# A change to a kernel

A Trainium2 kernel in Tile for eight cores. Each change is traced through the code before it is run; then its result is given, and at the end why.

## The inputs

From the reference program:

~~~python
D_MODEL = 2048
BATCH = 1
SEQ = 256
DEPTH = 1
DEC_BATCH = 1
DEC_SEQ = 512
PAST_LEN = 128
H_A = 8
DK_A = 128
DV_A = 128
W_A = H_A * DV_A
CONV_DIM = 2 * H_A * DK_A + H_A * DV_A
KCONV = 5
CHUNK = 64
H_B = 8
Q_LORA = 1536
KV_LORA = 512
D_NOPE = 128
D_ROPE = 64
DV_B = 128
W_B = H_B * DV_B
Q_BLOCK = 128
ROPE_THETA = 10000.0
EPS = 1e-6
IN_SPLITS = (CONV_DIM, W_A, H_A, H_A, H_A, H_A, Q_LORA, KV_LORA, D_ROPE, W_B, D_MODEL, D_MODEL)
N_IN = sum(IN_SPLITS)
kernel_name = 'hybrid_gdn_mla_gated_encoder'
_drawn_inputs = setup_float32
def setup_float32(seed: int = 0) -> dict:
    key = jax.random.key(0)
    ks = jax.random.split(key, 24)
    nrm = lambda k, shape, fan: jax.random.normal(k, shape, jnp.float32) * (fan ** -0.5)
    gain = lambda k, shape: 1.0 + 0.02 * jax.random.normal(k, shape, jnp.float32)
    def dt_bias(k):
        dt = jnp.exp(jax.random.uniform(k, (DEPTH, H_A), jnp.float32) * (math.log(0.1) - math.log(0.001)) + math.log(0.001))
        return dt + jnp.log(-jnp.expm1(-dt))
    def a_log(k):
        return jnp.log(jax.random.uniform(k, (DEPTH, H_A), jnp.float32, 1.0, 16.0))
    return {
        'x_prompt': jax.random.normal(ks[0], (BATCH, SEQ, D_MODEL), jnp.float32),
        'x_sample': jax.random.normal(ks[1], (DEC_BATCH, DEC_SEQ, D_MODEL), jnp.float32),
        'norm_in': gain(ks[2], (DEPTH, D_MODEL)),
        'w_in': nrm(ks[3], (DEPTH, D_MODEL, N_IN), D_MODEL),
        'conv_w': nrm(ks[4], (DEPTH, KCONV, CONV_DIM), KCONV),
        'a_log_f': a_log(ks[5]),
        'dt_bias_f': dt_bias(ks[6]),
        'a_log_b': a_log(ks[7]),
        'dt_bias_b': dt_bias(ks[8]),
        'o_norm_a': gain(ks[9], (DEPTH, DV_A)),
        'q_a_norm': gain(ks[10], (DEPTH, Q_LORA)),
        'w_q_b': nrm(ks[11], (DEPTH, Q_LORA, H_B * (D_NOPE + D_ROPE)), Q_LORA),
        'kv_a_norm': gain(ks[12], (DEPTH, KV_LORA)),
        'w_kv_b': nrm(ks[13], (DEPTH, KV_LORA, H_B * (D_NOPE + DV_B)), KV_LORA),
        'w_pa': nrm(ks[14], (DEPTH, W_A, D_MODEL), W_A),
        'w_pb': nrm(ks[15], (DEPTH, W_B, D_MODEL), W_B),
        'w_out': nrm(ks[16], (DEPTH, D_MODEL, D_MODEL), D_MODEL),
        'norm_f': gain(ks[17], (D_MODEL,)),
    }
def setup_float32(seed=0):
    import zlib
    import numpy as np
    out = dict(_drawn_inputs(seed))
    spreads = {}
    factors = {'norm_in': 5.514, 'o_norm_a': 28.193, 'q_a_norm': 8.0, 'kv_a_norm': 8.0, 'norm_f': 7.974}
    for name, (base, spread) in spreads.items():
        noise = np.random.default_rng([zlib.crc32(name.encode()), seed]).standard_normal(out[name].shape)
        drawn = base * np.exp(spread * noise) if base else spread * noise
        out[name] = __import__('jax').numpy.asarray(drawn.astype(out[name].dtype))
    for name, factor in factors.items():
        out[name] = (out[name] * factor).astype(out[name].dtype)
    return out
def setup_inputs():
    return {k: jnp.asarray(v).astype(jnp.bfloat16) for k, v in setup_float32(0).items()}
~~~

## The kernel

This version passes the check below. Parts that the changes do not touch are left out, as marked.

~~~python
from contextlib import ExitStack
import ml_dtypes
import numpy as np
from concourse import bass, mybir
from concourse.libnrt import PhysicalAddress, get_dma_mask_from_physical, logical_to_physical_core_id
BF = mybir.dt.bfloat16
F32 = mybir.dt.float32
AF = mybir.ActivationFunctionType
ALU = mybir.AluOpType
AX = mybir.AxisListType.X
ET = mybir.EngineType
GROUP = [list(range(8))]
EPS = 1e-6
NT = 6
ALL = ("core_a", "core_b", "hbm")
SEGS = ((0, 256), (256, 512))
def input_shard_spec():
    return {
        "w_q_b": (None, None, ALL),
        "w_kv_b": (None, None, ALL),
        "w_pa": (None, None, ALL),
        "w_pb": (None, None, ALL),
# ... lines 23 to 35 left out
        same = (j // (2 * b)) == (c // (2 * b))
# ... lines 37 to 45 left out
def kernel(tc, ins, outs):
    nc = tc.nc
    with ExitStack() as es:
        pid = nc.partition_id()
        R = es.enter_context(tc.sbuf_pool(name="R", bufs=1))
        C = es.enter_context(tc.sbuf_pool(name="c", bufs=1))
        W = es.enter_context(tc.sbuf_pool(name="wk", bufs=1))
        RO = es.enter_context(tc.sbuf_pool(name="rot", bufs=2))
        PS = es.enter_context(tc.psum_pool(name="ps", bufs=3))
        es.enter_context(tc.manual_schedule(engines={ET.PE, ET.Activation, ET.DVE, ET.SP}))
        _body(tc, nc, ins, outs, pid, R, C, W, RO, PS)
def _body(tc, nc, ins, outs, pid, R, C, W, RO, PS):
# ... lines 58 to 65 left out
    V, S, G, T, SY = nc.vector, nc.scalar, nc.gpsimd, nc.tensor, nc.sync
    K = 1024
    def psum(tag, shape, dt=F32, bufs=3):
        return PS.tile(shape, dt, tag=tag, name=tag, bufs=bufs)
    zer = C.tile([128, 512], BF, name="zer")
    G.memset(zer[:], 0.0)
    xs = R.tile([96, 2048], BF, offset=68 * K, name="xs")
    SY.dma_start(out=xs[0:32, :], in_=ins["x_prompt"][0, bass.ds(pid * 32, 32), :])
    SY.dma_start(out=xs[32:96, :], in_=ins["x_sample"][0, bass.ds(pid * 64, 64), :])
    cbt = C.tile([128, 128 + 1792 + 512], BF, name="cbt")
    SY.dma_start(out=cbt[:, 0:128], in_=cb_d[:, 0:128])
    ginb = C.tile([128, 16], BF, name="ginb")
    SY.dma_start(out=ginb[:], in_=ins["norm_in"].rearrange("o (k p) -> p (o k)", p=128))
    ident = cbt[:, 0:128]
    lv = cbt[:, 128:1920].rearrange("p (l d c) -> p l d c", l=7, d=2)
    trib = cbt[:, 1920:2176].rearrange("p (d c) -> p d c", d=2)
    mneg = cbt[:, 2176:2432].rearrange("p (d c) -> p d c", d=2)
    gin = C.tile([128, 16], F32, name="gin")
    def load_w(slot, off, cols=128):
        wt = R.tile([128, 16, cols], BF, offset=(24 + 4 * slot) * K, name=f"w{off}")
        SY.dma_start(out=wt[:], in_=w_in[:, bass.ds(pid * cols + off, cols)].rearrange("(k p) c -> p k c", p=128))
        return wt
    O_A, O_Q, O_R, O_GA, O_GB, O_MA, O_MB = 4096, 4128, 6176, 3072, 6240, 7264, 9312
    wk = load_w(0, 1024)
    ones = C.tile([128, 128], BF, name="ones")
    G.memset(ones[:], 1.0)
    onesf = C.tile([128, 128], F32, name="onesf")
# ... lines 93 to 95 left out
    for s in range(3):
        rw = [R.tile([128, n + 4], BF, offset=108 * K + s * 1600 + sg * 544, name=f"raw{s}{sg}") for sg, (_, n) in enumerate(SEGS)]
        for sg, (_, n) in enumerate(SEGS):
            G.memset(rw[sg][:, 0:2], 0.0)
            G.memset(rw[sg][:, n + 2:n + 4], 0.0)
        raws.append(rw)
    xg = [R.tile([128, 8, 4, 96], BF, offset=6 * K * j, name=f"xg{j}") for j in range(4)]
    ss = C.tile([96, 2], F32, name="ss")
    rs = C.tile([96, 1], F32, name="rs")
    def xn(sg, k):
        return xg[k // 4][:, :, k % 4, 0:32] if sg == 0 else xg[k // 4][:, :, k % 4, 32:96]
    mhalf = C.tile([128, 16], F32, name="mhalf")
    G.memset(mhalf[:], -0.5)
    def rsqrt(out, in_, bias):
        if bias:
            G.tensor_scalar(out=out, in0=in_, scalar1=bias, scalar2=1.0, op0=ALU.add, op1=ALU.mult)
            in_ = out
        n = int(np.prod(out.shape[1:]))
        mh = mhalf[0:out.shape[0], 0:n]
        if len(out.shape) == 3:
            mh = mh.rearrange("p (a b) -> p a b", a=out.shape[1])
        G.tensor_tensor(out=out, in0=in_, in1=mh, op=ALU.pow)
    R2048 = float(np.sqrt(2048.0))
    warm = C.tile([128, 1], F32, name="warm")
    S.activation(out=warm[:], in_=zer[:, 0:1], func=AF.Exp)
    junk = [R.tile([96, 1024], BF, offset=(60 + 2 * j) * K, name=f"junk{j}") for j in range(2)]
    S.activation(out=junk[0][:], in_=xs[:, 0:1024], func=AF.Square, scale=1.0 / R2048, accum_out=ss[:, 0:1])
    V.tensor_tensor_reduce(out=junk[1][:], in0=xs[:, 1024:2048], in1=xs[:, 1024:2048], scale=1.0 / 2048, scalar=0.0,
                           op0=ALU.mult, op1=ALU.add, accum_out=ss[:, 1:2])
    V.scalar_tensor_tensor(out=rs[:], in0=ss[:, 0:1], scalar=EPS, in1=ss[:, 1:2], op0=ALU.add, op1=ALU.add)
    rsqrt(rs[:], rs[:], 0.0)
    V.tensor_copy(out=gin[:], in_=ginb[:])
    xsend = [R.tile([128, 4, 96], BF, offset=64 * K + 768 * j, name=f"xsend{j}") for j in range(4)]
    with tc.collective(replica_groups=GROUP, shared_outs=[x[:] for x in xg], sems=4) as cc:
        def xscale(j):
            V.tensor_scalar(out=xs[:, j * 512:(j + 1) * 512], in0=xs[:, j * 512:(j + 1) * 512], scalar1=rs[:], scalar2=None, op0=ALU.mult)
        pts = {}
        def xtr(j):
            pts[j] = psum("gd", [128, 4, 96], BF)
            for kk in range(4):
                T.transpose(pts[j][:, kk, :], xs[:, (4 * j + kk) * 128:(4 * j + kk + 1) * 128], ident[0:96, 0:96])
# ... lines 137 to 139 left out
        for j in range(4):
# ... lines 141 to 143 left out
            for kk in range(2):
                k = 4 * j + kk
                S.activation(out=xsend[j][:, kk, :], in_=pt[:, kk, :], func=AF.Copy, scale=gin[:, k:k + 1])
            V.tensor_tensor(out=xsend[j][:, 2:4, :], in0=pt[:, 2:4, :],
                            in1=gin[:, 4 * j + 2:4 * j + 4].unsqueeze(2).broadcast_to((128, 2, 96)), op=ALU.mult)
            if j < 2:
                xscale(j + 2)
            if j == 3:
                gate = R.tile([128, 2], BF, offset=28 * K, name="gate")
                V.tensor_copy(out=gate[:], in_=xsend[3][:, 2, 0:2])
            inc = cc.remote_dma_broadcast_einops(xg[j][:].rearrange("p r k t -> p r (k t)"), xsend[j][:].rearrange("p k t -> p (k t)"),
                                                 remote_sem=cc.sems[j], repeat="R p f -> S p R f")
            cc.wait_inc(cc.sems[j], inc, acquire=[xg[j][:]])
    wq_a = R.tile([128, 16, 128], BF, offset=28 * K, name="wq_a")
    for h in range(2):
        SY.dma_start(out=wq_a[:, 8 * h:8 * h + 8, :],
                     in_=w_in[h * 1024:h * 1024 + 1024, bass.ds(pid * 128, 128)].rearrange("(k p) c -> p k c", p=128))
    cw = C.tile([128, 3, 5], BF, name="cw")
    cwf = C.tile([128, 3, 5], F32, name="cwf")
    for s in (1, 0, 2):
        SY.dma_start(out=cw[:, s, :], in_=ins["conv_w"][0][:, bass.ds(pid * 128 + s * 1024, 128)].rearrange("k c -> c k"))
    wabr = C.tile([128, 16, 96], BF, name="wabr")
    SY.dma_start(out=wabr[:, :, 0:64], in_=w_in[:, O_R:O_R + 64].rearrange("(k p) c -> p k c", p=128))
    SY.dma_start(out=wabr[:, :, 64:96], in_=w_in[:, O_A:O_A + 32].rearrange("(k p) c -> p k c", p=128))
    wv = load_w(2, 2048)
    wlat = load_w(3, O_Q, 256)
    SY.dma_start(out=cbt[:, 128:], in_=cb_d[:, 128:])
    cft = C.tile([128, 640], F32, name="cft")
    SY.dma_start(out=cft[:], in_=cf_d[:, :])
    tri = cft[:, 0:256].rearrange("p (d c) -> p d c", d=2)
    cs = cft[:, 256:640].rearrange("p (a t c) -> p a t c", a=2, t=NT)
    hp = C.tile([128, 4], F32, name="hp")
    hpb = C.tile([128, 4], BF, name="hpb")
    for n, k in enumerate(("a_log_f", "a_log_b", "dt_bias_f", "dt_bias_b")):
        SY.dma_start(out=hpb[:, n:n + 1], in_=ins[k].broadcast_to((128, 1)))
    onab = C.tile([128, 1], BF, name="onab")
    SY.dma_start(out=onab[:], in_=ins["o_norm_a"].rearrange("o p -> p o"))
    lgain = C.tile([128, 16], BF, name="lgain")
    SY.dma_start(out=lgain[:, 0:12], in_=ins["q_a_norm"].rearrange("o (k p) -> p (o k)", p=128))
    SY.dma_start(out=lgain[:, 12:16], in_=ins["kv_a_norm"].rearrange("o (k p) -> p (o k)", p=128))
    lg2 = C.tile([128, 2], F32, name="lg2")
    def project(wt, evac, c0=0, segs=(0, 1)):
        for sg in segs:
            n = SEGS[sg][1]
            pp = psum("acc", [128, n])
            for k in range(16):
                T.matmul(pp[:], lhsT=wt[:, k, c0:c0 + 128], rhs=xn(sg, k), start=(k == 0), stop=(k == 15))
                if k % 4 == 3:
                    if k == 15:
                        evac(pp, sg)
                    yield 4 * n / 1950.0
    def run(gen):
        for _ in gen:
            pass
    chan = [W.tile([128, 768], BF, name=f"ch{s}") for s in range(3)]
    caccs = {}
    def ev_conv(s):
        def ev(pp, sg):
            t0, n = SEGS[sg]
            raw = raws[s][sg]
            S.activation(out=raw[:, 2:n + 2], in_=pp[:], func=AF.Copy)
            if sg == 0:
                caccs[s] = R.tile([128, 768], F32, offset=(105 if s == 0 else 102) * K, name=f"cacc{s}")
            acc = caccs[s]
            V.tensor_scalar(out=acc[:, t0:t0 + n], in0=raw[:, 0:n], scalar1=cwf[:, s, 0:1], scalar2=None, op0=ALU.mult)
            for k in range(1, 5):
                V.scalar_tensor_tensor(out=acc[:, t0:t0 + n], in0=raw[:, k:k + n], scalar=cwf[:, s, k:k + 1],
                                       in1=acc[:, t0:t0 + n], op0=ALU.mult, op1=ALU.add)
        return ev
    def silu(s):
        acc = caccs[s]
        th = RO.tile([128, 768], BF, name="th", bufs=1)
        S.activation(out=th[:], in_=acc[:], func=AF.Tanh, scale=0.5)
        V.scalar_tensor_tensor(out=chan[s][:], in0=th[:], scalar=1.0, in1=acc[:], op0=ALU.add, op1=ALU.mult)
    ktok = W.tile([128, NT, 128], BF, name="ktok")
    qtok = W.tile([128, NT, 128], BF, name="qtok")
    vtok = W.tile([128, NT, 128], BF, name="vtok")
    kT = W.tile([128, 768], BF, name="kT")
    qT = W.tile([128, 768], BF, name="qT")
    def l2_a(s):
        sq = RO.tile([128, 768], BF, name="sq")
        V.tensor_tensor(out=sq[:], in0=chan[s][:], in1=chan[s][:], op=ALU.mult)
        return sq
    def l2_b(s, sq):
        pp = psum("gd", [128, NT])
        for t in range(NT):
            T.matmul(pp[:, t:t + 1], lhsT=sq[:, t * 128:(t + 1) * 128], rhs=ones[:, 0:1], start=True, stop=True)
        nss = W.tile([128, NT], F32, name=f"nss{s}")
        nrs = W.tile([128, NT], F32, name=f"nrs{s}")
        m = 128.0 if s == 0 else 1.0
        V.tensor_scalar(out=nss[:], in0=pp[:], scalar1=m, scalar2=4 * EPS * m, op0=ALU.mult, op1=ALU.add)
        rsqrt(nrs[:], nss[:], 0.0)
        pt = psum("gd", [128, NT, 128], BF)
        for t in range(NT):
            T.transpose(pt[:, t, :], chan[s][:, t * 128:(t + 1) * 128], ident)
        return pt, nrs
    def l2_c(s, pt, nrs):
        V.tensor_tensor(out=(qtok, ktok)[s][:], in0=pt[:], in1=nrs[:].unsqueeze(2).broadcast_to((128, NT, 128)), op=ALU.mult)
    def l2_d(s):
        src, dst = (qtok, ktok)[s], (qT, kT)[s]
        pt = psum("gd", [128, 768], BF)
        for t in range(NT):
            T.transpose(pt[:, t * 128:(t + 1) * 128], src[:, t, :], ident)
        S.activation(out=dst[:], in_=pt[:], func=AF.Copy)
    acc4 = {sg: psum("acc", [128, n]) for sg, (_, n) in enumerate(SEGS)}
    V.tensor_copy(out=cwf[:], in_=cw[:])
    for j in range(4):
# ... lines 251 to 255 left out
    LW = 2 * 768 + 24
    lat_t = {}
    sg_t = [W.tile([128, 768], BF, name=f"sg{i}") for i in range(2)]
    gm = [W.tile([128, 768], BF, name=f"gm{m}") for m in range(4)]
    tail = {}
    def allgather(dst, src, pat="R p f -> S p R f"):
        with tc.collective(replica_groups=GROUP, shared_outs=[dst], sems=1) as cc:
            (recv,) = cc.sems
            inc = cc.remote_dma_broadcast_einops(dst, src, remote_sem=recv, repeat=pat)
            cc.wait_inc(recv, inc, acquire=[dst])
    def f_lat():
        lsendf = R.tile([128, LW // 2], F32, offset=96 * K, name="lsend")
        lsend = lsendf[:].bitcast(BF)
        sqs = [RO.tile([128, 768], BF, name="sq") for m in range(2)]
        for m in range(2):
            def ev(pp, sg, m=m):
                t0, n = SEGS[sg]
                V.tensor_scalar(out=lsend[:, m * 768 + t0:m * 768 + t0 + n], in0=pp[:], scalar1=lg2[:, m:m + 1], scalar2=None, op0=ALU.mult)
                S.activation(out=sqs[m][:, t0:t0 + n], in_=pp[:], func=AF.Square)
            yield from project(wlat, ev, c0=m * 128)
        yield 0.5
        st = psum("acc", [128, NT, 2])
# ... lines 278 to 280 left out
        V.tensor_copy(out=lsendf[:, 768:LW // 2], in_=st[:].rearrange("p t m -> p (t m)"))
        latgf = R.tile([128, 8, LW // 2], F32, offset=56 * K, name="latg")
# ... lines 283 to 286 left out
    def f_gates():
        wgm.append(load_w(2, O_MB, 256))
        for i, wt in enumerate((wga, wgb)):
            def ev(pp, sg, i=i):
                t0, n = SEGS[sg]
                th = RO.tile([128, 512], BF, name="thg")
                S.activation(out=th[:, 0:n], in_=pp[:], func=AF.Tanh, scale=0.5)
                V.scalar_tensor_tensor(out=sg_t[i][:, t0:t0 + n], in0=th[:, 0:n], scalar=1.0, in1=pp[:], op0=ALU.add, op1=ALU.mult)
            yield from project(wt, ev)
            if i == 0:
                V.tensor_scalar(out=sg_t[0][:], in0=sg_t[0][:], scalar1=ona[:], scalar2=None, op0=ALU.mult)
    def f_gm():
        wgm.append(load_w(0, O_MA, 256))
        for m in range(4):
            def ev(pp, sg, m=m):
                t0, n = SEGS[sg]
                S.activation(out=gm[m][:, t0:t0 + n], in_=pp[:], func=AF.Tanh, scale=0.5)
                V.tensor_scalar(out=gm[m][:, t0:t0 + n], in0=gm[m][:, t0:t0 + n], scalar1=0.5, scalar2=0.5, op0=ALU.mult, op1=ALU.add)
            yield from project(wgm[m // 2], ev, c0=(m % 2) * 128)
    att = {}
    def att_head():
# ... lines 308 to 310 left out
        lss = W.tile([128, 2, NT], F32, name="lss")
        l2 = W.tile([128, 2, 12], F32, name="l2")
        V.tensor_reduce(out=l2[:, 0, :], in_=lst[:, 0:6, :].rearrange("p r f -> p f r"), axis=AX, op=ALU.add)
        V.tensor_reduce(out=l2[:, 1, :], in_=lst[:, 6:8, :].rearrange("p r f -> p f r"), axis=AX, op=ALU.add)
        V.tensor_reduce(out=lss[:].rearrange("p a t -> p (a t)"), in_=l2[:].rearrange("p a (t m) -> p (a t) m", m=2), axis=AX, op=ALU.add)
        lrs = W.tile([128, 2, NT], F32, name="lrs")
        V.tensor_scalar(out=lss[:, 0, :], in0=lss[:, 0, :], scalar1=1.0 / 1536, scalar2=None, op0=ALU.mult)
        V.tensor_scalar(out=lss[:, 1, :], in0=lss[:, 1, :], scalar1=1.0 / 512, scalar2=None, op0=ALU.mult)
        rsqrt(lrs[:], lss[:], EPS)
        att["lrs"], att["latg"] = lrs, latg
    def f_proj():
        lrs, latg = att["lrs"], att["latg"]
        def lat(j, t):
            return latg[:, j // 2, (j % 2) * 768 + t * 128:(j % 2) * 768 + (t + 1) * 128]
        qt = R.tile([128, NT, 256], BF, offset=87 * K, name="qt")
        kt = R.tile([128, NT, 256], BF, offset=90 * K, name="kt")
        vt = R.tile([128, NT, 128], BF, offset=93 * K, name="vt")
        G.memset(qt[:, :, 192:256], 0.0)
        G.memset(kt[:, :, 192:256], 0.0)
        qpe = R.tile([128, NT, 64], F32, offset=96768, name="qpe")
        for t in range(NT):
            pk = psum("acc", [128, 256])
            for j in range(4):
                T.matmul(pk[:], lhsT=lat(12 + j, t), rhs=wkv[:, j, :], start=(j == 0), stop=(j == 3))
            S.activation(out=kt[:, t, 0:128], in_=pk[:, 0:128], func=AF.Copy, scale=lrs[:, 1, t:t + 1])
            V.tensor_scalar(out=vt[:, t, :], in0=pk[:, 128:256], scalar1=lrs[:, 1, t:t + 1], scalar2=None, op0=ALU.mult)
            yield 0.55
            pq = psum("acc", [128, 192])
            for j in range(12):
                T.matmul(pq[:], lhsT=lat(j, t), rhs=wq[:, j, :], start=(j == 0), stop=(j == 11))
                if j == 5:
                    yield 0.6
            S.activation(out=qt[:, t, 0:128], in_=pq[:, 0:128], func=AF.Copy, scale=lrs[:, 0, t:t + 1])
            V.tensor_scalar(out=qpe[:, t, :], in0=pq[:, 128:192], scalar1=lrs[:, 0, t:t + 1], scalar2=None, op0=ALU.mult)
            yield 0.6
        wp = {}
        for nm in ("w_pb", "w_pa"):
            wp[nm] = R.tile([128, 8, 256], BF, offset=(56 + 4 * len(wp)) * K, name=nm)
            SY.dma_start(out=wp[nm][:], in_=ins[nm][0].rearrange("(k p) c -> p k c", p=128))
        wo = R.tile([128, 16, 256], BF, offset=64 * K, name="wo")
        SY.dma_start(out=wo[:], in_=ins["w_out"][0].rearrange("(k p) c -> p k c", p=128))
        gf = W.tile([128, 256], BF, name="gf")
        SY.dma_start(out=gf[:], in_=ins["norm_f"].rearrange("(o c) -> o c", o=1).broadcast_to((128, 256)))
        tail.update(wp=wp, wo=wo, gf=gf)
        yield 0.01
        for src, dst in ((abr[:, :, 0:64], kt), (qpe, qt)):
            t1, t2 = src[:, :, 0:32], src[:, :, 32:64]
            a = RO.tile([128, NT, 32], F32, name="ra", bufs=1)
            b = RO.tile([128, NT, 32], F32, name="rb", bufs=1)
            G.tensor_tensor(out=a[:], in0=t1, in1=cs[:, 0], op=ALU.mult)
            G.tensor_tensor(out=b[:], in0=t2, in1=cs[:, 1], op=ALU.mult)
            G.tensor_tensor(out=dst[:, :, 128:160], in0=a[:], in1=b[:], op=ALU.subtract)
            a2 = RO.tile([128, NT, 32], F32, name="ra2", bufs=1)
            b2 = RO.tile([128, NT, 32], F32, name="rb2", bufs=1)
            e2 = G if dst is kt else V
            e2.tensor_tensor(out=a2[:], in0=t1, in1=cs[:, 1], op=ALU.mult)
            e2.tensor_tensor(out=b2[:], in0=t2, in1=cs[:, 0], op=ALU.mult)
            e2.tensor_tensor(out=dst[:, :, 160:192], in0=a2[:], in1=b2[:], op=ALU.add)
        tr = {}
        for n, (nm, src, c0) in enumerate((("k", kt, 0), ("kp", kt, 128), ("q", qt, 0), ("qp", qt, 128))):
            pt = psum("acc", [128, 768], BF)
            for t in range(NT):
                T.transpose(pt[:, t * 128:(t + 1) * 128], src[:, t, c0:c0 + 128], ident)
            dst = R.tile([128, 768], BF, offset=96 * K + 1536 * n, name=f"T{nm}")
            if n % 2 == 0:
                V.tensor_copy(out=dst[:], in_=pt[:])
            else:
                S.activation(out=dst[:], in_=pt[:], func=AF.Copy)
            tr[nm] = dst
            yield 0.45
        att.update(tr=tr, vt=vt)
    def f_soft():
        tr, vt = att["tr"], att["vt"]
        ob = W.tile([128, 768], BF, name="ob")
        sc = float(192 ** -0.5)
        st = {}
        def scores(t):
            k0, nk = (0, 2) if t < 2 else (2, 4)
            ksl = slice(k0 * 128, (k0 + nk) * 128)
            qsl = slice(t * 128, (t + 1) * 128)
# ... lines 391 to 393 left out
            mx = RO.tile([128, 1], F32, name="mx")
            V.reduce_max(out=mx[:], in_=pp[:], axis=AX)
            V.tensor_scalar(out=mx[:], in0=mx[:], scalar1=-sc, scalar2=None, op0=ALU.mult)
            pb = RO.tile([128, 512], BF, name="pb")
            sm = RO.tile([128, 1], F32, name="sm")
            S.activation(out=pb[:, 0:nk * 128], in_=pp[:], func=AF.Exp, scale=sc, bias=mx[:], accum_out=sm[:])
            V.reciprocal(out=sm[:], in_=sm[:])
            V.tensor_scalar(out=pb[:, 0:nk * 128], in0=pb[:, 0:nk * 128], scalar1=sm[:], scalar2=None, op0=ALU.mult)
            st[t] = (k0, nk, pb)
        def ptrans(t):
            k0, nk, pb = st[t]
            pt = psum("acc", [128, nk * 128], BF)
            for k in range(nk):
                T.transpose(pt[:, k * 128:(k + 1) * 128], pb[:, k * 128:(k + 1) * 128], ident)
            pT = RO.tile([128, 512], BF, name="pT")
            S.activation(out=pT[:, 0:nk * 128], in_=pt[:], func=AF.Copy)
            st[t] = (k0, nk, pT)
        def pv(t):
            k0, nk, pT = st[t]
            qsl = slice(t * 128, (t + 1) * 128)
            po = psum("acc", [128, 128])
            for k in range(nk):
                T.matmul(po[:], lhsT=vt[:, k0 + k, :], rhs=pT[:, k * 128:(k + 1) * 128], start=(k == 0), stop=(k == nk - 1))
            V.scalar_tensor_tensor(out=ob[:, qsl], in0=po[:], scalar=0.5, in1=sg_t[1][:, qsl], op0=ALU.mult, op1=ALU.mult)
# ... lines 418 to 427 left out
        obg = R.tile([128, 8, 768], BF, offset=80 * K + 512, name="obg")
        allgather(obg[:], ob[:])
        tail["obg"] = obg
    def f_mix(a, m, ratio):
        debt = 0.0
        for c in a:
            yield c
            debt += c * ratio
            while debt > 0:
                c = next(m, None)
                if c is None:
                    break
                debt -= c
                yield c
    def chain():
        yield from f_lat()
        yield from f_gates()
        att_head()
        g = f_gm()
        for _ in range(3):
            yield next(g)
        yield from f_mix(f_proj(), g, 0.15)
        yield from f_mix(f_soft(), g, 1.5)
        yield from g
    filler = chain()
    fstate = [0.0]
    def fill(us):
        fstate[0] += us
        while fstate[0] > 0:
            c = next(filler, None)
            if c is None:
                fstate[0] = 0.0
                return
            fstate[0] -= c
    wga = load_w(0, O_GA)
    def stepped(gen, at):
        for i, _ in enumerate(gen):
            if i in at:
                at[i]()
    sq, nt = {}, {}
    def silu_sq(s):
        silu(s)
        sq[s] = l2_a(s)
    asend = R.tile([96, 100], F32, offset=72 * K, name="asend")
    G.memset(asend[:, 64:68], 0.0)
    def abr_own():
        pp = psum("acc", [96, 96])
        for k in range(16):
            T.matmul(pp[:], lhsT=xsend[k // 4][:, k % 4, :], rhs=wabr[:, k, :], start=(k == 0), stop=(k == 15))
        S.activation(out=asend[:, 0:64], in_=pp[:, 0:64], func=AF.Copy)
        S.activation(out=asend[:, 68:100], in_=pp[:, 64:96], func=AF.Copy)
    stepped(project(wq_a, ev_conv(0)), {5: lambda: silu_sq(1), 6: abr_own})
    araw = R.tile([96, 8, 100], F32, offset=73 * K, name="araw")
    allgather(araw[:], asend[:])
    G.tensor_copy(out=araw[:, :, 64:68], in_=araw[:, :, 68:100].rearrange("p r (f h) -> p r f h", f=4)[:, :, :, bass.ds(pidg, 1)].rearrange("p r f o -> p r (f o)"))
    abr = W.tile([128, NT, 68], F32, name="abr")
    for a in range(4):
        SY.dma_start(out=abr[32 * a:32 * a + 32, 0:2, :], in_=araw[0:32, a:8:4, 0:68])
    for a in range(2):
        SY.dma_start(out=abr[64 * a:64 * a + 64, 2:6, :], in_=araw[32:96, a:8:2, 0:68])
    stepped(project(wv, ev_conv(2)), {6: lambda: nt.update(k=l2_b(1, sq[1])), 7: lambda: silu_sq(0)})
    V.tensor_copy(out=lg2[:], in_=lgain[:, bass.ds(pid * 2, 2)])
    fill(1.6)
    l2_c(1, *nt["k"])
    wgb = load_w(1, O_GB)
    wq = R.tile([128, 12, 192], BF, offset=80 * K + 512, name="wq")
    SY.dma_start(out=wq[:], in_=ins["w_q_b"][0].rearrange("(k p) c -> p k c", p=128))
    wkv = R.tile([128, 4, 256], BF, offset=85 * K, name="wkv")
    SY.dma_start(out=wkv[:], in_=ins["w_kv_b"][0].rearrange("(k p) c -> p k c", p=128))
    V.tensor_copy(out=hp[:], in_=hpb[:])
    ona = C.tile([128, 1], F32, name="ona")
    V.tensor_scalar(out=ona[:], in0=onab[:], scalar1=0.5, scalar2=None, op0=ALU.mult)
    fill(3.5)
    nt["q"] = l2_b(0, sq[0])
    l2_d(1)
    beta = W.tile([128, 2, NT], F32, name="beta")
    S.activation(out=beta[:], in_=abr[:, :, 66:68].rearrange("p t d -> p d t"), func=AF.Tanh, scale=0.5)
    V.tensor_scalar(out=beta[:], in0=beta[:], scalar1=0.5, scalar2=0.5, op0=ALU.mult, op1=ALU.add)
    xgt = W.tile([128, 2, NT], F32, name="xgt")
    sp = W.tile([128, 2, NT], F32, name="sp")
    for d in range(2):
        V.tensor_scalar(out=xgt[:, d, :], in0=abr[:, :, 64 + d], scalar1=hp[:, 2 + d:3 + d], scalar2=None, op0=ALU.add)
    nal = W.tile([128, 2], F32, name="nal")
    S.activation(out=nal[:], in_=hp[:, 0:2], func=AF.Exp)
    S.activation(out=sp[:], in_=xgt[:], func=AF.Abs)
    S.activation(out=sp[:], in_=sp[:], func=AF.Exp, scale=-1.0)
    S.activation(out=sp[:], in_=sp[:], func=AF.Ln, bias=1.0)
    fill(3.0)
    l2_c(0, *nt["q"])
    V.scalar_tensor_tensor(out=xgt[:], in0=xgt[:], scalar=0.0, in1=sp[:], op0=ALU.max, op1=ALU.add)
    g = W.tile([128, 2, NT], F32, name="g")
    for d in range(2):
        V.tensor_scalar(out=g[:, d, :], in0=xgt[:, d, :], scalar1=nal[:, d:d + 1], scalar2=-1.0, op0=ALU.mult, op1=ALU.mult)
    ghb = W.tile([128, 2, NT], BF, name="ghb")
    glb = W.tile([128, 2, NT], BF, name="glb")
    V.tensor_copy(out=ghb[:], in_=g[:])
    V.tensor_tensor(out=glb[:], in0=g[:], in1=ghb[:], op=ALU.subtract)
# ... lines 525 to 530 left out
    gc = W.tile([128, 24], F32, name="gc")
    V.tensor_copy(out=gc[:], in_=pc[:])
    egc = W.tile([128, 24], F32, name="egc")
    S.activation(out=egc[:], in_=gc[:], func=AF.Exp)
    kd = W.tile([128, 12], F32, name="kd")
    V.tensor_tensor(out=kd[:], in0=gc[:, 12:24], in1=gc[:, 0:12], op=ALU.subtract)
    S.activation(out=kd[:], in_=kd[:], func=AF.Exp)
# ... lines 538 to 541 left out
    for t in range(NT):
        T.transpose(pt[:, t * 128:(t + 1) * 128], chan[2][:, t * 128:(t + 1) * 128], ident)
    S.activation(out=vtok[:].rearrange("p t c -> p (t c)"), in_=pt[:], func=AF.Copy, scale=0.5)
    pgs = [psum("ot", [128, 2, 128], bufs=2), psum("ot", [128, 4, 128], bufs=2)]
    TP = ((0, 2), (2, 4))
# ... lines 547 to 551 left out
    for d in range(2):
        E[d] = R.tile([128, 6, 128], BF, offset=44 * K + 1536 * d, name=f"E{d}")
        AT[d] = R.tile([128, 6, 128], BF, offset=47 * K + 1536 * d, name=f"AT{d}")
        aT[d] = R.tile([128, 6, 128], BF, offset=50 * K + 1536 * d, name=f"aT{d}")
        ke[d] = R.tile([128, 6, 128], BF, offset=53 * K + 1536 * d, name=f"ke{d}")
        qe[d] = R.tile([128, 6, 128], BF, offset=123 * K + 1536 * d, name=f"qe{d}")
        kdec[d] = R.tile([128, 6, 128], BF, offset=126 * K + 1536 * d, name=f"kdec{d}")
        dif = RO.tile([128, 6, 128], F32, name="dif", bufs=1)
        er = RO.tile([128, 6, 128], BF, name="er", bufs=1)
        for h in range(2):
            pr = psum("gd", [128, 3, 128])
            for u in range(3):
                for n, gg in enumerate((ghb, glb)):
                    T.matmul(pr[:, u, :], lhsT=gg[:, d, h * 3 + u:h * 3 + u + 1].broadcast_to((128, 128)), rhs=trib[:, d, :], start=(n == 0), stop=(n == 1))
            for u in range(3):
                t = h * 3 + u
                V.scalar_tensor_tensor(out=dif[:, t, :], in0=pr[:, u, :], scalar=gc[:, d * 6 + t:d * 6 + t + 1], in1=mneg[:, d, :],
                                       op0=ALU.subtract, op1=ALU.add)
            S.activation(out=er[:, h * 3:h * 3 + 3, :], in_=pr[:], func=AF.Exp)
            fill(1.0)
        S.activation(out=E[d][:], in_=dif[:], func=AF.Exp)
        (V, G)[d].tensor_tensor(out=AT[d][:], in0=E[d][:], in1=beta[:, d, :].unsqueeze(2).broadcast_to((128, 6, 128)), op=ALU.mult)
        G.tensor_tensor(out=qe[d][:].rearrange("p t c -> p (t c)"), in0=er[:].rearrange("p t c -> p (t c)"), in1=qT[:], op=ALU.mult)
    def masked(l, d, eng):
        bt = RO.tile([128, 6, 128], BF, name=f"bt{d}")
        eng.tensor_tensor(out=bt[:], in0=AT[d][:], in1=lv[:, l, d, :].unsqueeze(1).broadcast_to((128, 6, 128)), op=ALU.mult)
        return bt
    def half(ap, b, par):
        return ap.rearrange("p t (n two b) -> p t n two b", two=2, b=b)[:, :, :, par, :]
    U, Tm = {}, {}
    for d in range(2):
# ... lines 583 to 585 left out
        U[d] = R.tile([128, 6, 128], BF, offset=114 * K + 1536 * d, name=f"U{d}")
        V.tensor_tensor(out=U[d][:], in0=ident.unsqueeze(1).broadcast_to((128, 6, 128)), in1=bt[:], op=ALU.subtract)
# ... lines 588 to 591 left out
        Tm[d] = R.tile([128, 6, 128], BF, offset=117 * K + 1536 * d, name=f"Tm{d}")
        S.activation(out=Tm[d][:], in_=pt[:], func=AF.Copy)
    bts = {(1, d): masked(1, d, (V, G)[d]) for d in range(2)}
    for t0, n in TP:
# ... lines 596 to 602 left out
    for l in range(1, 7):
        b = 2 ** l
        X = {}
        for d in range(2):
            ev, od = (0, 1) if d == 0 else (1, 0)
            X[d] = RO.tile([128, 6, 128], BF, name=f"X{d}")
            G.memset(half(X[d][:], b, od), 0.0)
            px = psum("gd", [128, 6, 64])
            for u in range(6):
                T.matmul(px[:, u, :], lhsT=bts[l, d][:, u, :], rhs=half(Tm[d][:], b, ev)[:, u], start=True, stop=True)
            S.activation(out=half(X[d][:], b, ev), in_=px[:].rearrange("p t (n b) -> p t n b", b=b), func=AF.Copy)
            if l < 6:
                bts[l + 1, d] = masked(l + 1, d, (V, G)[d])
        if l < 5:
            dst, col = ((ke, egc), (kdec, kd))[(l - 1) // 2]
            d = (l - 1) % 2
            for t in range(NT):
                S.activation(out=dst[d][:, t, :], in_=ktok[:, t, :], func=AF.Copy, scale=col[:, d * 6 + t:d * 6 + t + 1])
        fill(1.2)
        if l < 6:
            for d in range(2):
                ev, od = (0, 1) if d == 0 else (1, 0)
                pw = psum("gd", [128, 6, 64])
                for u in range(6):
                    T.matmul(pw[:, u, :], lhsT=U[d][:, u, :], rhs=half(X[d][:], b, ev)[:, u], start=True, stop=True)
                V.tensor_tensor(out=half(Tm[d][:], b, ev), in0=half(Tm[d][:], b, ev), in1=pw[:].rearrange("p t (n b) -> p t n b", b=b), op=ALU.subtract)
        for d in range(2):
            ev, od = (0, 1) if d == 0 else (1, 0)
            pu = psum("ot", [128, 6, 64], bufs=2)
            for u in range(6):
# ... lines 633 to 637 left out
    for d in range(2):
        nwT[d] = R.tile([128, 6, 128], BF, offset=120 * K + 1536 * d, name=f"nwT{d}")
        for h in range(2):
            pw = psum("gd", [128, 3, 128])
            for u in range(3):
                T.matmul(pw[:, u, :], lhsT=ke[d][:, h * 3 + u, :], rhs=U[d][:, h * 3 + u, :], start=True, stop=True)
            S.activation(out=nwT[d][:, h * 3:h * 3 + 3, :], in_=pw[:], func=AF.Copy, scale=-1.0)
        fill(0.5)
    oa = W.tile([128, 768], BF, name="oa")
    oP = [psum("ot", [128, 2, 128], bufs=2), psum("ot", [128, 4, 128], bufs=2)]
    for sg, (_, n) in enumerate(SEGS):
        T.matmul(oP[sg][:].rearrange("p t c -> p (t c)"), lhsT=zer[:, 0:128], rhs=zer[:, 0:n], start=True, stop=False)
    chains = [(0, 0, [0, 1]), (0, 1, [1, 0]), (1, 0, [2, 3, 4, 5]), (1, 1, [5, 4, 3, 2])]
    state = {}
    oss = W.tile([128, NT], F32, name="oss")
    ors = W.tile([128, NT], F32, name="ors")
    R128 = float(np.sqrt(128.0))
    def o_norm1(sg):
        t0, n = SEGS[sg]
        for t in range(t0 // 128, (t0 + n) // 128):
            junk = RO.tile([128, 128], BF, name="junko")
            S.activation(out=junk[:], in_=oP[sg][:, t - t0 // 128, :], func=AF.Square, scale=1.0 / R128, accum_out=oss[:, t:t + 1])
        c = slice(t0 // 128, (t0 + n) // 128)
        rsqrt(ors[:, c], oss[:, c], EPS)
    def o_norm1b(sg):
        t0, n = SEGS[sg]
        c = slice(t0 // 128, (t0 + n) // 128)
        on = R.tile([128, n], BF, offset=102 * K + 1536 * sg, name=f"on{sg}")
        V.tensor_tensor(out=on[:].rearrange("p (t c) -> p t c", c=128), in0=oP[sg][:],
                        in1=ors[:, c].unsqueeze(2).broadcast_to((128, n // 128, 128)), op=ALU.mult)
        return on
    def o_norm2(sg, on):
        t0, n = SEGS[sg]
        pp = psum("gd", [128, n], BF)
        for u in range(n // 128):
            T.transpose(pp[:, u * 128:(u + 1) * 128], on[:, u * 128:(u + 1) * 128], ident)
        V.tensor_tensor(out=oa[:, t0:t0 + n], in0=pp[:], in1=sg_t[0][:, t0:t0 + n], op=ALU.mult)
    for step in range(4):
        act = [(ci,) + c for ci, c in enumerate(chains) if step < len(c[2])]
        vns = {}
        for ci, sg, d, tiles in act:
            t = tiles[step]
            Sb = state.get(ci)
            pv = psum("gd", [128, 128])
            T.matmul(pv[:], lhsT=U[d][:, t, :], rhs=vtok[:, t, :], start=True, stop=Sb is None)
            if Sb is not None:
                T.matmul(pv[:], lhsT=nwT[d][:, t, :], rhs=Sb[:], start=False, stop=True)
            vn = RO.tile([128, 128], BF, name=f"vn{ci}")
            S.activation(out=vn[:], in_=pv[:], func=AF.Copy, scale=beta[:, d, t:t + 1])
            vns[ci] = vn
        fill(0.9)
        for ci, sg, d, tiles in act:
            t = tiles[step]
            td = d * 6 + t
            Sb = state.get(ci)
            if step + 1 < len(tiles):
                pS = psum("gd", [128, 128])
                T.matmul(pS[:], lhsT=kdec[d][:, t, :], rhs=vns[ci][:], start=True, stop=True)
                Sn = RO.tile([128, 128], BF, name=f"S{ci}")
                if Sb is None:
                    V.tensor_copy(out=Sn[:], in_=pS[:])
                else:
                    V.scalar_tensor_tensor(out=Sn[:], in0=Sb[:], scalar=egc[:, 12 + td:13 + td], in1=pS[:], op0=ALU.mult, op1=ALU.add)
                state[ci] = Sn
            oo = oP[sg][:, t - 2 * sg, :]
            last = step + 1 == len(tiles)
            T.matmul(oo, lhsT=aT[d][:, t, :], rhs=vns[ci][:], start=False, stop=False)
            if Sb is not None:
                T.matmul(oo, lhsT=qe[d][:, t, :], rhs=Sb[:], start=False, stop=last and d == 1)
        fill(0.9)
        if step == 1:
            o_norm1(0)
        if step == 2:
            o_norm2(0, o_norm1b(0))
    o_norm1(1)
    fill(2.8)
    ons = o_norm1b(1)
    fill(1.5)
    o_norm2(1, ons)
    oag = R.tile([128, 8, 768], BF, offset=44 * K, name="oag")
    allgather(oag[:], oa[:])
    fill(1000.0)
    obg, wp, wo, gf = tail["obg"], tail["wp"], tail["wo"], tail["gf"]
    def final(i):
        fss = W.tile([128, 2], F32, name=f"fss{i}")
        V.tensor_reduce(out=fss[:], in_=fins[i][:, :, :, 128].rearrange("p r t -> p t r"), axis=AX, op=ALU.add)
        V.tensor_tensor(out=fss[:], in0=fss[:], in1=pays[i][:, :, 128], op=ALU.add)
        V.tensor_scalar(out=fss[:], in0=fss[:], scalar1=1.0 / 2048, scalar2=None, op0=ALU.mult)
        rsqrt(fss[:], fss[:], EPS)
        finb = fins[i][:].rearrange("p r t c -> p (r t c)").bitcast(BF).rearrange("p (r t c) -> p r t c", r=7, t=2)
        payb = pays[i][:].rearrange("p t c -> p (t c)").bitcast(BF).rearrange("p (t c) -> p t c", t=2)
        for u in range(2):
            t = 2 * i + u
            yo = R.tile([128, 8, 256], BF, offset=(44 + 4 * (t % 3)) * K, name=f"yo{t}")
            if u == 0:
                V.tensor_scalar(out=yo[:, 0, :], in0=payb[:, u, 0:256], scalar1=fss[:, u:u + 1], scalar2=None, op0=ALU.mult)
                V.tensor_scalar(out=yo[:, 1:8, :], in0=finb[:, :, u, 0:256], scalar1=fss[:, u:u + 1], scalar2=None, op0=ALU.mult)
            else:
                S.activation(out=yo[:, 0, :], in_=payb[:, u, 0:256], func=AF.Copy, scale=fss[:, u:u + 1])
                S.activation(out=yo[:, 1:8, :], in_=finb[:, :, u, 0:256], func=AF.Copy, scale=fss[:, u:u + 1])
            dst = outs[0][0, t * 128:(t + 1) * 128, :] if t < 2 else outs[1][0, (t - 2) * 128:(t - 1) * 128, :]
            SY.dma_start(out=dst, in_=yo[:].rearrange("p r c -> p (r c)"))
    mb = R.tile([128, 2, 768], BF, offset=29 * K, name="mb")
    for m in range(2):
        for (t0, n) in SEGS:
            pp = psum("acc", [128, n])
            for k in range(8):
                T.matmul(pp[:], lhsT=wp["w_pb"][:, k, m * 128:(m + 1) * 128], rhs=obg[:, k, t0:t0 + n], start=(k == 0), stop=(k == 7))
            V.tensor_tensor(out=mb[:, m, t0:t0 + n], in0=pp[:], in1=gm[m][:, t0:t0 + n], op=ALU.mult)
    xr = R.tile([128, NT, 256], BF, offset=32 * K, name="xr")
    SY.dma_start(out=xr[:, 0:2, :], in_=ins["x_prompt"][0, :, bass.ds(pid * 256, 256)].rearrange("(t p) c -> p t c", p=128))
    SY.dma_start(out=xr[:, 2:6, :], in_=ins["x_sample"][0, :, bass.ds(pid * 256, 256)].rearrange("(t p) c -> p t c", p=128))
    mgs, fins, pays = [], [], {}
    for i in range(3):
        mgs.append(R.tile([128, 8, 512], BF, offset=(103 + 8 * i) * K, name=f"mg{i}"))
        fins.append(R.tile([128, 7, 2, 129], F32, offset=i * 7232, name=f"fin{i}"))
        G.memset(fins[i][:], 0.0)
    with tc.collective(replica_groups=GROUP, shared_outs=[x[:] for x in mgs + fins], sems=6) as cc:
        for i in range(3):
            sl = slice(i * 256, (i + 1) * 256)
            ms = R.tile([128, 2, 256], BF, offset=26 * K + 1024 * i, name=f"ms{i}")
            for m in range(2):
                pp = psum("acc", [128, 256])
                for k in range(8):
                    T.matmul(pp[:], lhsT=wp["w_pa"][:, k, m * 128:(m + 1) * 128], rhs=oag[:, k, sl], start=(k == 0), stop=(k == 7))
                tm = R.tile([128, 256], F32, offset=(95 + m) * K, name=f"tm{i}{m}")
                V.tensor_tensor(out=tm[:], in0=pp[:], in1=gm[2 + m][:, sl], op=ALU.mult)
                V.tensor_tensor(out=ms[:, m, :], in0=tm[:], in1=mb[:, m, sl], op=ALU.add)
            inc = cc.remote_dma_broadcast_einops(mgs[i][:], ms[:].rearrange("p m t -> p (m t)"), remote_sem=cc.sems[i], repeat="R p f -> S p R f")
            cc.wait_inc(cc.sems[i], inc, acquire=[mgs[i][:]])
        for i in range(3):
            pay = pays[i] = R.tile([128, 2, 129], F32, offset=97 * K + 1056 * i, name=f"pay{i}")
            payb = pay[:].rearrange("p t c -> p (t c)").bitcast(BF).rearrange("p (t c) -> p t c", t=2)
            for u in range(2):
                t = 2 * i + u
                pp = psum("acc", [128, 256])
                for j in range(16):
                    c0 = (j % 2) * 256 + u * 128
                    T.matmul(pp[:], lhsT=mgs[i][:, j // 2, c0:c0 + 128], rhs=wo[:, j, :], start=(j == 0), stop=(j == 15))
                y = R.tile([128, 256], F32, offset=(93 + t % 2) * K, name=f"y{t}")
                V.tensor_tensor(out=y[:], in0=pp[:], in1=xr[:, t, :], op=ALU.add)
                V.tensor_tensor(out=payb[:, u, 0:256], in0=y[:], in1=gf[:], op=ALU.mult)
                junk2 = R.tile([128, 256], BF, offset=101 * K, name=f"junk2{t}")
                S.activation(out=junk2[:], in_=y[:], func=AF.Square, accum_out=pay[:, u, 128:129])
            for arm in tc.SwitchCoreId([ET.Pool], n=128):
                rank = arm.logical % 8
                base = arm.logical - rank
                dst = PhysicalAddress.from_phys(logical_to_physical_core_id(base, arm.node_id_4))
                if rank == 0:
                    phys = [logical_to_physical_core_id(base + r, arm.node_id_4) for r in range(1, 8)]
                    n = sum(get_dma_mask_from_physical(p, dst.phys).bit_count() for p in phys)
                    cc.wait_inc(cc.sems[3 + i], n, acquire=[fins[i][:]])
                else:
                    cc.remote_dma(fins[i][:, rank - 1], pay[:], remote_sem=cc.sems[3 + i], pid=dst.pnc, routing_id=dst.rid,
                                  dma_engine_mask=get_dma_mask_from_physical(arm.pa.phys, dst.phys))
            if i > 0:
                final(i - 1)
        final(2)
~~~

## The check

Each version is built for the chip and then run in the instruction-level simulator with its race detector on. The run must end, and the outputs must be finite and agree with the reference within bounds. A version can fail by a data race, a semaphore race, a deadlock, NaN or inf, wrong values, a read of memory that it has not written, or a refusal by the build. The simulator fills memory that was never written with NaN and refuses most reads of bytes that still belong to an earlier tile. Tile gives a tile its slot at its first write; tiles of one tag take their slots in the order in which the code first writes them, while other ready work may be reordered; a deadlock over slots is found when the kernel is built.

## Change 1, to the kernel above

~~~diff
--- before.py
+++ after.py
@@ -718,25 +718,20 @@
     allgather(oag[:], oa[:])
     fill(1000.0)
     obg, wp, wo, gf = tail["obg"], tail["wp"], tail["wo"], tail["gf"]
+    TG = ((0, 1), (2, 3), (4,), (5,))
     def final(i):
-        fss = W.tile([128, 2], F32, name=f"fss{i}")
+        nt = len(TG[i])
+        fss = W.tile([128, nt], F32, name=f"fss{i}")
         V.tensor_reduce(out=fss[:], in_=fins[i][:, :, :, 128].rearrange("p r t -> p t r"), axis=AX, op=ALU.add)
-        V.tensor_tensor(out=fss[:], in0=fss[:], in1=pays[i][:, :, 128], op=ALU.add)
-        V.tensor_scalar(out=fss[:], in0=fss[:], scalar1=1.0 / 2048, scalar2=None, op0=ALU.mult)
-        rsqrt(fss[:], fss[:], EPS)
-        finb = fins[i][:].rearrange("p r t c -> p (r t c)").bitcast(BF).rearrange("p (r t c) -> p r t c", r=7, t=2)
-        payb = pays[i][:].rearrange("p t c -> p (t c)").bitcast(BF).rearrange("p (t c) -> p t c", t=2)
-        for u in range(2):
-            t = 2 * i + u
+        rsqrt(fss[:], fss[:], 0.0)
+        finb = fins[i][:].rearrange("p r t c -> p (r t c)").bitcast(BF).rearrange("p (r t c) -> p r t c", r=9, t=nt)
+        for u, t in enumerate(TG[i]):
             yo = R.tile([128, 8, 256], BF, offset=(44 + 4 * (t % 3)) * K, name=f"yo{t}")
-            if u == 0:
-                V.tensor_scalar(out=yo[:, 0, :], in0=payb[:, u, 0:256], scalar1=fss[:, u:u + 1], scalar2=None, op0=ALU.mult)
-                V.tensor_scalar(out=yo[:, 1:8, :], in0=finb[:, :, u, 0:256], scalar1=fss[:, u:u + 1], scalar2=None, op0=ALU.mult)
-            else:
-                S.activation(out=yo[:, 0, :], in_=payb[:, u, 0:256], func=AF.Copy, scale=fss[:, u:u + 1])
-                S.activation(out=yo[:, 1:8, :], in_=finb[:, :, u, 0:256], func=AF.Copy, scale=fss[:, u:u + 1])
+            V.tensor_scalar(out=yo[:, 0:5, :], in0=finb[:, 0:5, u, 0:256], scalar1=fss[:, u:u + 1], scalar2=None, op0=ALU.mult)
+            S.activation(out=yo[:, 5:8, :], in_=finb[:, 5:8, u, 0:256], func=AF.Copy, scale=fss[:, u:u + 1])
             dst = outs[0][0, t * 128:(t + 1) * 128, :] if t < 2 else outs[1][0, (t - 2) * 128:(t - 1) * 128, :]
-            SY.dma_start(out=dst, in_=yo[:].rearrange("p r c -> p (r c)"))
+            with tc.If(pid == 0):
+                SY.dma_start(out=dst, in_=yo[:].rearrange("p r c -> p (r c)"))
     mb = R.tile([128, 2, 768], BF, offset=29 * K, name="mb")
     for m in range(2):
         for (t0, n) in SEGS:
@@ -747,15 +742,19 @@
     xr = R.tile([128, NT, 256], BF, offset=32 * K, name="xr")
     SY.dma_start(out=xr[:, 0:2, :], in_=ins["x_prompt"][0, :, bass.ds(pid * 256, 256)].rearrange("(t p) c -> p t c", p=128))
     SY.dma_start(out=xr[:, 2:6, :], in_=ins["x_sample"][0, :, bass.ds(pid * 256, 256)].rearrange("(t p) c -> p t c", p=128))
-    mgs, fins, pays = [], [], {}
+    mgs, fins = [], []
     for i in range(3):
         mgs.append(R.tile([128, 8, 512], BF, offset=(103 + 8 * i) * K, name=f"mg{i}"))
-        fins.append(R.tile([128, 7, 2, 129], F32, offset=i * 7232, name=f"fin{i}"))
-        G.memset(fins[i][:], 0.0)
-    with tc.collective(replica_groups=GROUP, shared_outs=[x[:] for x in mgs + fins], sems=6) as cc:
+    off = 0
+    for i, ts in enumerate(TG):
+        fins.append(R.tile([128, 9, len(ts), 129], F32, offset=off, name=f"fin{i}"))
+        off += -(-9 * len(ts) * 129 * 4 // 32) * 32
+        G.memset(fins[i][:, 1:8], 0.0)
+        G.memset(fins[i][:, 8], EPS)
+    with tc.collective(replica_groups=GROUP, shared_outs=[x[:] for x in mgs] + [x[:, 1:8] for x in fins], sems=7) as cc:
         for i in range(3):
             sl = slice(i * 256, (i + 1) * 256)
-            ms = R.tile([128, 2, 256], BF, offset=26 * K + 1024 * i, name=f"ms{i}")
+            ms = R.tile([128, 2, 256], BF, offset=97 * K + 1024 * i, name=f"ms{i}")
             for m in range(2):
                 pp = psum("acc", [128, 256])
                 for k in range(8):
@@ -765,20 +764,19 @@
                 V.tensor_tensor(out=ms[:, m, :], in0=tm[:], in1=mb[:, m, sl], op=ALU.add)
             inc = cc.remote_dma_broadcast_einops(mgs[i][:], ms[:].rearrange("p m t -> p (m t)"), remote_sem=cc.sems[i], repeat="R p f -> S p R f")
             cc.wait_inc(cc.sems[i], inc, acquire=[mgs[i][:]])
-        for i in range(3):
-            pay = pays[i] = R.tile([128, 2, 129], F32, offset=97 * K + 1056 * i, name=f"pay{i}")
-            payb = pay[:].rearrange("p t c -> p (t c)").bitcast(BF).rearrange("p (t c) -> p t c", t=2)
-            for u in range(2):
-                t = 2 * i + u
+        for i, ts in enumerate(TG):
+            pay = fins[i][:, 0]
+            payb = pay.rearrange("p t c -> p (t c)").bitcast(BF).rearrange("p (t c) -> p t c", t=len(ts))
+            for u, t in enumerate(ts):
                 pp = psum("acc", [128, 256])
                 for j in range(16):
-                    c0 = (j % 2) * 256 + u * 128
-                    T.matmul(pp[:], lhsT=mgs[i][:, j // 2, c0:c0 + 128], rhs=wo[:, j, :], start=(j == 0), stop=(j == 15))
+                    c0 = (j % 2) * 256 + (t % 2) * 128
+                    T.matmul(pp[:], lhsT=mgs[t // 2][:, j // 2, c0:c0 + 128], rhs=wo[:, j, :], start=(j == 0), stop=(j == 15))
                 y = R.tile([128, 256], F32, offset=(93 + t % 2) * K, name=f"y{t}")
                 V.tensor_tensor(out=y[:], in0=pp[:], in1=xr[:, t, :], op=ALU.add)
                 V.tensor_tensor(out=payb[:, u, 0:256], in0=y[:], in1=gf[:], op=ALU.mult)
                 junk2 = R.tile([128, 256], BF, offset=101 * K, name=f"junk2{t}")
-                S.activation(out=junk2[:], in_=y[:], func=AF.Square, accum_out=pay[:, u, 128:129])
+                S.activation(out=junk2[:], in_=y[:], func=AF.Square, scale=1.0 / R2048, accum_out=pay[:, u, 128:129])
             for arm in tc.SwitchCoreId([ET.Pool], n=128):
                 rank = arm.logical % 8
                 base = arm.logical - rank
@@ -786,10 +784,10 @@
                 if rank == 0:
                     phys = [logical_to_physical_core_id(base + r, arm.node_id_4) for r in range(1, 8)]
                     n = sum(get_dma_mask_from_physical(p, dst.phys).bit_count() for p in phys)
-                    cc.wait_inc(cc.sems[3 + i], n, acquire=[fins[i][:]])
+                    cc.wait_inc(cc.sems[3 + i], n, acquire=[fins[i][:, 1:8]])
                 else:
-                    cc.remote_dma(fins[i][:, rank - 1], pay[:], remote_sem=cc.sems[3 + i], pid=dst.pnc, routing_id=dst.rid,
+                    cc.remote_dma(fins[i][:, rank], pay, remote_sem=cc.sems[3 + i], pid=dst.pnc, routing_id=dst.rid,
                                   dma_engine_mask=get_dma_mask_from_physical(arm.pa.phys, dst.phys))
             if i > 0:
                 final(i - 1)
-        final(2)
+        final(len(TG) - 1)
~~~

### Trace

1. Hunks in order.
 - `final`: adds `TG`, with groups of 2, 2, 1 and 1 tiles. `fss` becomes `[128, nt]`. The own-payload add, the 1/2048 scale and the EPS bias go. The `yo` writes split rows 0:5 to DVE and 5:8 to ACT. The output DMA moves under `tc.If(pid == 0)`.
 - Setup: `pays` goes. Four `fins` of `[128, 9, nt, 129]` get computed offsets, with memsets of rows 1:8 (zero) and row 8 (EPS). `shared_outs` uses rows 1:8, and `sems=7`.
 - `ms` moves from 26K to 97K.
 - Payload: `pay` is row 0 of `fins[i]`. The lhsT becomes `mgs[t // 2]`, and Square gains a scale.
 - Send: target row `rank`, acquire rows 1:8. The last call is `final(3)`.

2. Offsets of `fins`. Two-tile groups take 9·2·129·4 = 9288 bytes. `-(-9 * ... // 32)` negates the product first, so it is a ceiling: 291·32 = 9312. One-tile groups take 4644, rounded to 4672.
 - fin0: 0..9288.
 - fin1: 9312..18600.
 - fin2: 18624..23268.
 - fin3: 23296..27940.
There is no mutual overlap. `mb` starts at 29·1024 = 29696, above 27940.

3. Does fin3 destroy a live weight? `load_w(0, O_MA, 256)` fills 24576..32768. Its last reader is `project(wgm[m // 2], ...)` in `f_gm`, drained by `fill(1000.0)` before the memsets. `mb` already took bytes of that same tile. The xg tiles at 0..24576 have their last projection reads in that drain too. The new Pool memsets write those bytes as first writes of tiles in the same pool, so Tile orders them behind the old readers. The old `ms` at 26K would have collided with fin3 (26624 < 27940), which is why it moved.

4. `ms` at 97K: `[128, 2, 256]` bf16 is 1024 bytes, so the three cover 97K..100K. `tm` holds 95K..97K, `y` 93K..95K, `junk2` starts at 101K, and mg0 at 103K. The former `pay` tiles at 97K no longer exist. Earlier residents are `Tk`, `Tkp` and `Tq` (96K + 1536n), consumed in the attention that `fill(1000.0)` ends. Nothing later writes 97K..100K while the broadcast reads `ms`. Closed.

5. Every byte of `fins` before the first read. Row 0, tile u: bf16 columns 0:256 come from the multiply by `gf`, and float column 128 from `accum_out=pay[:, u, 128:129]`. Float 128 occupies bf16 256:258, which the data does not touch. Rows 1:8 are zeroed, and row 8 is EPS. The reduce reads column 128 of nine rows, each of which has a writer. `finb` is read only in rows 0:8. No NaN arises on nonzero ranks either: they reduce own value + zeros + EPS.

6. Arithmetic. Square with scale 1/sqrt(2048) accumulates the sum of y²/2048 per core. Eight rows give the mean, and row 8 adds EPS once. `rsqrt(fss[:], fss[:], 0.0)` skips the bias and raises to -0.5. That equals the old sum/2048 + EPS. `R2048` is defined in the same body. The in-place Pool pow on SBUF operands is a form already present at `rsqrt(rs[:], rs[:], 0.0)`, and it does not touch PSUM.

7. Tile mapping, by hand.
 - i=0: t=0,1 from `mgs[0]`, c0 = 0 or 256, plus 0 or 128.
 - i=1: t=2,3 from `mgs[1]`.
 - i=2: t=4 from `mgs[2]`, plus 0.
 - i=3: t=5 from `mgs[2]`, plus 128.
The largest slice end is 256 + 128 + 128 = 512, the width of `mg`. All three `mgs` are acquired in the preceding loop. u is 0 for t=5, so it indexes inside nt=1.

8. Views. `pay.rearrange("p t c -> p (t c)")` on row 0 merges contiguous dims of 258 or 129 floats. After the bitcast it is 516 or 258 bf16, divided by t into 258 each. `finb` has 9·nt·258 elements, matching r=9, t=nt. Slicing `finb[:, 0:5, u, 0:256]` gives `[128, 5, 256]`, as `yo[:, 0:5, :]` has. Dim 0 remains the partition. DVE and ACT write disjoint SBUF rows of `yo`, and PSUM is not involved.

9. Remote rows. Ranks 1..7 target rows 1..7, all inside `shared_outs` `[:, 1:8]`. Rank 0's row 0 is local, and no peer writes it. On ranks 1..7, row 0 is the DMA source, and after the send only `final` touches it, reading. On rank 0 the reduce overlaps the acquired rows, so it follows `cc.wait_inc(cc.sems[3 + i], n, acquire=[fins[i][:, 1:8]])`. `n` sums the mask bits of seven senders, one DMA each per group. Does a semaphore serve two groups? The indices are 3, 4, 5, 6 with seven allocated, so each has its own. Arrival before rank 0's memset: the zeroing precedes the collective that declares those rows shared.

10. Removed waits. The own-payload dependence went through `pays`; it is now a read of row 0 in the same reduce, after the ACT accumulator and the DVE product. Scaling on DVE is gone and the Pool pow reads the reduce's output directly; Tile draws that edge.

11. `yo` slots: 44K + 4K·(t % 3). t=3 reuses t=0's bytes and must follow its output DMA, now inside the If. On core 0 the DMA runs; elsewhere it is skipped. Tile's tracking covers instructions in `tc.If`, which is scheduled as a unit. `oag` at 44K..56K was last read by the `w_pa` matmuls, before any group's payload.

12. Could the If block stall? Its condition derives from the core id, so it needs no data. In program order `final(0)` follows group 1's Pool switch on every core, and peers' sends wait on their own payloads, not on rank 0's output. Rank 0 waiting on groups 0 and 1 is therefore satisfied without its own output. No cycle is visible. Whether `pid == 0` is accepted by the builder inside a collective under `manual_schedule` the Trainium skill does not say; no printed line contradicts it.

13. Do other cores' missing outputs matter? Nonzero ranks previously wrote results built from zero rows, which are wrong, so the passing version's checked output can only be core 0's.

14. Left out: parts of `f_lat`, `att_head` and `scores`; none holds a name that this diff moves. `fss` adds one small `W` tile, so no space sum is needed.

15. Weighing: no certain fault. The riskiest new access is row 0 used as payload and send source within a tile whose other rows are remote targets; it closes with `shared_outs=... [x[:, 1:8] for x in fins]` and the row index `rank` ≥ 1. The residual risk is the conditional output DMA. The forecast is that the version passes.

Verdict before the run: it passes the check (chance of passing: 73 in 100).

### Result

The version passed the check.

## Why change 1 passed

A near version deadlocked:

~~~text
concourse.bass_interp.DeadlockException: Deadlock detected!
Tile ms0_1946 (needed by I-1958, InstTensorTensor from kernel.py::764) is waiting for a slot of tag 'offset=26624 bytes=1024 bufs=1 align_bytes=32' of pool 'R' (bufs=1); live tiles on the bytes of that tag's free slots: fin3_1941.
Tile acc_2001 (needed by I-2002, InstMatmult from kernel.py::761) is waiting for a slot of tag 'acc' (without tag= or offset=, a tile's tag is its name) of pool 'ps' (bufs=3); all of that tag's slots are held by acc_1959, acc_1974, acc_1986.
If the tiles on a line above must be live at the same time, raise bufs= for their tag or give some of them another tag.
[cut]
~~~

From that version to this one:

~~~diff
--- before.py
+++ after.py
@@ -755,5 +755,5 @@
         for i in range(3):
             sl = slice(i * 256, (i + 1) * 256)
-            ms = R.tile([128, 2, 256], BF, offset=26 * K + 1024 * i, name=f"ms{i}")
+            ms = R.tile([128, 2, 256], BF, offset=97 * K + 1024 * i, name=f"ms{i}")
             for m in range(2):
                 pp = psum("acc", [128, 256])
~~~

The place most likely to break is where the grown `fins` meet the send buffers in pool `R`. With `off += -(-9 * len(ts) * 129 * 4 // 32) * 32` they start at 0, 9312, 18624 and 23296, so fin3 runs to 27940. The old `ms{i}` started at 26 * K = 26624, inside fin3.

The near version keeps that offset and differs only there. Its message shows `ms0_1946` waiting for the slot at `offset=26624 bytes=1024`, with `fin3_1941` live on those bytes. fin3 is first written by its memsets, ahead of `ms0`, and is released only after `final(3)`. Its payload needs `mgs[2]`, broadcast from `ms2` later in the same sequence. So `ms0` can never get its slot. The `acc` line is likely a consequence: three held accumulators wait for the `tm` and `ms` work to proceed.

Here `offset=97 * K + 1024 * i` puts the three `ms` tiles at 99328..102400. `tm` ends at 97K and `junk2` starts at 101K = 103424. The `pay` tiles that used 97K are gone, since `pay = fins[i][:, 0]`. The one-tile groups stay correct through `mgs[t // 2]` and `(t % 2) * 128`.

On a chip. No chip run of this version is shown, and a pass in the simulator leaves that open.

The trace in hindsight. The forecast was right. Steps 2 to 4 decided it: step 3 names the collision of 26624 with 27940, and step 4 clears the new place. Step 4's list "Earlier residents are `Tk`, `Tkp` and `Tq`" is incomplete: those three do overlap `ms`, but `lsend` at 96K, which runs over 98304..101424, also held these bytes earlier. Step 14 names only three of the left-out places; parts of `f_soft` and of the code that fills `U` and `Tm`, among others, are left out too, so its claim about their names cannot be checked from the printed code. Step 12's "Rank 0 waiting" treats `cc.wait_inc` as a wait; by default it executes nothing, and later accesses of the acquired rows wait. Step 12 left open whether the `tc.If` is accepted here; the pass settles that for the checker.

To carry over. When a change enlarges tiles placed by explicit offsets, add up their new end in bytes and check every tile first written later but needed before the enlarged tile is released; an overlap there is a slot deadlock found at build.
